# Four-layer hybrid network with sparse attention, convolution, pooling, recurrence and retention blocks

A Trainium2 kernel in Tile, and a series of changes to it. Each change is traced through the code, then its result is given.

Two Python generators, one per 128-row half of the sequence, each trace four layers, and `run` steps them alternately with program 1 four steps behind program 0. Each step takes a weight chunk, loaded by DMA and split into a high and a low part on ScalarE and VectorE, and accumulates three TensorE products per row block in a PSUM bank. Activations, norms, attention, convolution, pooling and the recurrence run between these steps on TensorE, ScalarE, VectorE and GpSimd. Temporaries come from tagged slots: nine `big`, eight `mid` and eight `small` in SBUF, and two `mm`, two `tr` and four `acc` banks in PSUM. Semaphore waits are derived from the recorded accesses of each tile, and a slot is reused once every access of its earlier tile is done.

## The inputs

The reference program's inputs, by name, type and shape:

~~~text
x: float32 [1, 256, 1024]
p: float32 [2, 1, 256, 256]
positions: int32 [1, 256]
norm_mix_pre: float32 [2, 1024]
w_in: float32 [2, 1024, 2640]
conv_dw: float32 [2, 31, 256]
conv_b: float32 [2, 256]
conv_ln_g: float32 [2, 256]
conv_ln_b: float32 [2, 256]
conv_pw: float32 [2, 256, 256]
pool_w: float32 [2, 4, 64, 64]
pool_scale: float32 [2, 256]
w_out: float32 [2, 1024, 1024]
norm_mix_post: float32 [2, 1024]
norm_mlp_pre: float32 [2, 1024]
w_up: float32 [2, 1024, 4096]
w_down: float32 [2, 4096, 1024]
norm_mlp_post: float32 [2, 1024]
ple_proj: float32 [2, 256, 1024]
ple_gate: float32 [2, 1024, 1024]
positions_2: int32 [256]
ffn1_pre_g_2: float32 [2, 1024]
ffn1_w_in_2: float32 [2, 1024, 5632]
ffn1_w_out_2: float32 [2, 2816, 1024]
ffn1_post_g_2: float32 [2, 1024]
mix_pre_g_2: float32 [2, 1024]
w_mix_in_2: float32 [2, 1024, 14336]
lru_conv_w_2: float32 [2, 4, 1024]
lru_conv_b_2: float32 [2, 1024]
lru_w_a_2: float32 [2, 16, 64, 64]
lru_b_a_2: float32 [2, 1024]
lru_w_x_2: float32 [2, 16, 64, 64]
lru_b_x_2: float32 [2, 1024]
lru_lambda_2: float32 [2, 1024]
w_lru_out_2: float32 [2, 1024, 1024]
w_ret_out_2: float32 [2, 2048, 1024]
sc_conv_w_2: float32 [2, 3, 1024]
w_sc_out_2: float32 [2, 1024, 1024]
w_mix_out_2: float32 [2, 1024, 1024]
mix_post_g_2: float32 [2, 1024]
ffn2_pre_g_2: float32 [2, 1024]
ffn2_w_in_2: float32 [2, 1024, 5632]
ffn2_w_out_2: float32 [2, 2816, 1024]
ffn2_post_g_2: float32 [2, 1024]
~~~

## The kernel

This version passes the check below. Parts that the changes do not touch are left out, as marked.

~~~python
from contextlib import ExitStack
import numpy as np
import concourse.bass as bass
import concourse.tile as tile
from concourse import mybir
from concourse.masks import make_identity
from concourse._compat import with_exitstack
F32 = mybir.dt.float32
F32R = mybir.dt.float32r
BF16 = mybir.dt.bfloat16
I32 = mybir.dt.int32
AF = mybir.ActivationFunctionType
ALU = mybir.AluOpType
AX = mybir.AxisListType
P = 128
D = 1024
SEQ = 256
KD = D // P
LAG = 4
SLOTS = 7
RAW = 4
BIG = 9
MID = 8
SMALL = 8
MP = 3
NEG = -1.0e30
GONE = -3.0e38
EPS = 1e-6
LN_EPS = 1e-5
WINDOWS = (2, 4, 8, 16)
CONV_K = 31
HIST = CONV_K - 1
DFF2 = 2816
GELU_C = 0.7978845608028654
MIX = {"xa": 0, "ya": 1024, "q": 2048, "k": 3072, "v": 4096, "g": 6144,
       "sb": 8192, "sc": 9216, "sh": 10240, "ga": 11264, "gb": 12288, "gc": 13312}
class Net:
    def __init__(self, ctx, tc, io, out):
        self.tc, self.nc, self.io, self.out = tc, tc.nc, io, out
        pool = lambda name, bufs, **k: ctx.enter_context(tc.tile_pool(name=name, bufs=bufs, **k))
        self.cp = pool("const", 1)
        self.raw_p = pool("raw", RAW)
        self.w_p = pool("w", SLOTS)
        self.x_p = pool("x", 3)
        self.wk = pool("work", 2)
        self.ps = pool("ps", 2, space=bass.MemoryType.PSUM)
        self.cache = {}
        self.pos = [0, 0]
        self.who = 0
        self.last = [None, None]
        self.shared = {}
    def tile(self, shape, tag, dtype=F32, bufs=2, pool=None):
        return (pool or self.wk).tile(shape, dtype, tag=tag, name=tag, bufs=bufs)
    def big(self, *shape):
        n = int(np.prod(shape))
        o = self.wk.tile([P, 1056], F32, tag="big", name="big", bufs=BIG)[:, :n]
        return o if len(shape) == 1 else self.shaped(o, shape)
    def mid(self, *shape):
        n = int(np.prod(shape))
        o = self.wk.tile([P, 512], F32, tag="mid", name="mid", bufs=MID)[:, :n]
        return o if len(shape) == 1 else self.shaped(o, shape)
    def small(self, *shape):
        n = int(np.prod(shape))
        o = self.wk.tile([P, 320], F32, tag="small", name="small", bufs=SMALL)[:, :n]
        return o if len(shape) == 1 else self.shaped(o, shape)
    @staticmethod
    def shaped(o, shape):
        names = "abcd"[:len(shape)]
        return o.rearrange("p (%s) -> p %s" % (" ".join(names), " ".join(names)), **dict(zip(names, shape)))
    def bank(self, tag):
        return self.ps.tile([P, 512], F32, tag=tag, name=tag, bufs={"mm": 2, "tr": 2, "acc": 4}[tag])
    def weights(self, t, load):
# ... lines 73 to 77 left out
        raw = self.raw_p.tile([P, 2, 512], F32, tag="raw", name="raw", bufs=RAW)
        hi = self.w_p.tile([P, 2, 512], F32R, tag="whi", name="whi", bufs=SLOTS)
        lo = self.w_p.tile([P, 2, 512], F32R, tag="wlo", name="wlo", bufs=SLOTS)
        width = load(raw)
        src = raw[:, :, :width]
        nc.scalar.activation(hi[:, :, :width], src, AF.Copy)
        nc.vector.tensor_sub(lo[:, :, :width], src, hi[:, :, :width].bitcast(F32))
        self.cache[i] = hi, lo
        return hi, lo
    def mm3(self, ps, lhs, k, rhs, j, width, start, stop):
        nc = self.nc
        xh, xl = lhs
        wh, wl = rhs
        o = ps[:, :width]
        nc.tensor.matmul(o, xh[:, k, :], wh[:, j, :width], start=start, stop=False)
        nc.tensor.matmul(o, xh[:, k, :], wl[:, j, :width], start=False, stop=False)
        self.last[self.who] = nc.tensor.matmul(o, xl[:, k, :], wh[:, j, :width], start=False, stop=stop)
    def cols(self, t, lhs, w, pieces, ps, ks=range(KD), first=True, last=True):
        ks = list(ks)
        c0, n = pieces[0]
        width = n * len(pieces)
        for c in range(0, len(ks), 2):
            k0 = ks[c]
            def load(raw):
                if len(pieces) == 1:
                    src = w[k0 * P:(k0 + 2) * P, c0:c0 + n].rearrange("(k p) c -> p k c", p=P)
                    self.nc.sync.dma_start(raw[:, :, :n], src)
                else:
                    step = pieces[1][0] - c0
                    for j in range(2):
                        src = w[(k0 + j) * P:(k0 + j + 1) * P, :].rearrange("p (s c) -> p s c", c=step)
                        self.nc.sync.dma_start(raw[:, j, :].rearrange("p (s c) -> p s c", s=2),
                                               src[:, c0 // step:c0 // step + 2, c0 % step:c0 % step + n])
                return width
            rhs = self.weights(t, load)
            for j in range(2):
                self.mm3(ps, lhs, k0 + j, rhs, j, width,
                         first and c + j == 0, last and c + j == len(ks) - 1)
            yield
    def rows(self, t, lhs, w, row0, nk, accs, first, last):
        for c in range(nk):
            def load(raw):
                self.nc.sync.dma_start(raw.rearrange("p h c -> p (h c)"),
                                       w[row0 + c * P:row0 + (c + 1) * P, :])
                return 512
            rhs = self.weights(t, load)
            for j in range(2):
                self.mm3(accs[j], lhs, c, rhs, j, 512, first and c == 0, last and c == nk - 1)
            yield
    def transpose(self, ps, j, src):
        self.nc.tensor.transpose(ps[:, j * P:(j + 1) * P], src, self.ident)
    def split(self, dst, k0, n, src):
        hi, lo = (d[:, k0:k0 + n, :] for d in dst)
        src = src.rearrange("p (k c) -> p k c", k=n)
        self.nc.scalar.activation(hi, src, AF.Copy)
        self.nc.vector.tensor_sub(lo, src, hi.bitcast(F32))
    def pair(self, n, tag, bufs):
        return (self.x_p.tile([P, n, P], F32R, tag=tag + "h", name=tag + "h", bufs=bufs),
                self.x_p.tile([P, n, P], F32R, tag=tag + "l", name=tag + "l", bufs=bufs))
    def turn(self, dst, k0, n, src):
        ps = self.bank("tr")
        for j in range(n):
            self.transpose(ps, j, src[:, j * P:(j + 1) * P])
        self.split(dst, k0, n, ps[:, :n * P])
    def turn_scaled(self, src, vec, c0):
        nc = self.nc
        dst = self.pair(KD, "x", 4)
# ... lines 145 to 156 left out
    def half_rsqrt(self, sums, n, eps, m=1):
        v = self.nc.vector
        s = lambda tag, dt=F32: self.tile([P, 4], tag, dt, bufs=4)[:, :m]
# ... lines 160 to 171 left out
    def sumsq(self, srcs):
        nc = self.nc
        ss = self.tile([P, 4], "ss", bufs=4)
        for j, src in enumerate(srcs):
            junk = self.tile([P, 1024], "junk", BF16, bufs=1)
            nc.scalar.activation(junk[:, :src.shape[-1]], src, AF.Square, accum_out=ss[:, j:j + 1])
        if len(srcs) == 2:
            nc.vector.tensor_add(ss[:, 2:3], ss[:, 0:1], ss[:, 1:2])
            return ss[:, 2:3]
        return ss[:, 0:1]
    def scaled(self, src, f, tag):
        o = self.tile([P, 1], tag, bufs=4)
        self.nc.vector.tensor_scalar(o, src, f, None, op0=ALU.mult)
        return o
    def pre_norm(self, t, vec, c0):
        h = self.h[t]
        x = self.turn_scaled(h, vec, c0)
        r = self.half_rsqrt(self.sumsq([h]), D, EPS)
        return x, r
    def add_normed(self, t, accs, gain, scale):
        nc, h = self.nc, self.h[t]
        r = self.half_rsqrt(self.sumsq(accs), D, EPS)
        for j in range(2):
            c = slice(512 * j, 512 * j + 512)
            tmp = self.mid(512)
            nc.vector.scalar_tensor_tensor(tmp, accs[j], r, gain[:, c], op0=ALU.mult, op1=ALU.mult)
            if scale == 1.0:
                nc.vector.tensor_add(h[:, c], tmp, h[:, c])
            else:
                nc.vector.scalar_tensor_tensor(h[:, c], tmp, scale, h[:, c], op0=ALU.mult, op1=ALU.add)
    def share(self, t, key, make):
        if t == 0:
            self.shared[key] = make()
        return self.shared[key]
    def gain(self, t, key, src):
        def make():
            g = self.big(D)
            self.nc.sync.dma_start(g, src.partition_broadcast(P))
            return g
        return self.share(t, key, make)
    def setup(self):
        nc, io, cp = self.nc, self.io, self.cp
        self.h = [cp.tile([P, D], F32, tag="h%d" % t, name="h%d" % t) for t in range(2)]
        for t in range(2):
            nc.scalar.dma_start(self.h[t], io["x"][t * P:(t + 1) * P, :])
        self.ident = cp.tile([P, P], F32, tag="ident", name="ident")
        make_identity(nc, self.ident)
        self.v1, self.v2 = [], []
        for l in range(2):
            a = cp.tile([P, 86], F32, tag="v1%d" % l, name="v1")
            nc.scalar.dma_start(a, io["vec1"][l])
            b = cp.tile([P, 112], F32, tag="v2%d" % l, name="v2")
            nc.scalar.dma_start(b, io["vec2"][l])
            self.v1.append(a)
            self.v2.append(b)
    def setup_next(self):
        nc, io, cp = self.nc, self.io, self.cp
        self.rope1 = [self.rope_table(io["positions"][t], io["freq"][0:8], 8, "ra%d" % t) for t in range(2)]
        self.rope2 = [self.rope_table(io["positions_2"][t], io["freq"][8:136], P, "rb%d" % t) for t in range(2)]
        self.causal = cp.tile([P, SEQ], F32, tag="causal", name="causal")
        nc.gpsimd.memset(self.causal, 0.0)
        nc.gpsimd.affine_select(self.causal[:, P:], self.causal[:, P:], pattern=[[-1, P]],
                                compare_op=ALU.is_ge, fill=NEG, base=0, channel_multiplier=1)
        self.poolw = cp.tile([P, 2, P], F32, tag="poolw", name="poolw")
        nc.gpsimd.memset(self.poolw, 0.0)
        self.cnt = cp.tile([P, 2, 16], F32, tag="cnt", name="cnt")
        nc.scalar.dma_start(self.cnt, io["pool_count"])
        self.decay = cp.tile([P, 4, 2, P], F32, tag="decay", name="decay")
        nc.scalar.dma_start(self.decay, io["decay"])
        self.hln = []
        for l in range(2):
            w = cp.tile([P, 4], F32, tag="hln%d" % l, name="hln")
            nc.vector.tensor_scalar(w, self.v1[l][:, 18:22], 0.5, None, op0=ALU.mult)
            self.hln.append(w)
    def setup_late(self):
        nc, cp = self.nc, self.cp
        self.lam = []
        for l in range(2):
            w = cp.tile([P, KD], F32, tag="lam%d" % l, name="lam")
            lam = self.v2[l][:, 80:88]
            m = self.small(KD)
            e = self.small(KD)
            q = self.small(KD)
            nc.vector.tensor_scalar(m, lam, -1.0, None, op0=ALU.mult)
            nc.vector.tensor_tensor(e, lam, m, op=ALU.min)
            nc.scalar.activation(e, e, AF.Exp)
            nc.vector.tensor_scalar(q, e, 1.0, None, op0=ALU.add)
            nc.scalar.activation(w, q, AF.Ln)
            d = self.small(KD)
            nc.vector.tensor_scalar(d, q, -1.0, None, op0=ALU.add)
            nc.vector.tensor_sub(d, e, d)
            nc.vector.reciprocal(q, q)
            nc.vector.tensor_mul(d, d, q)
            nc.vector.tensor_add(w, w, d)
            nc.vector.tensor_scalar(m, m, 0.0, None, op0=ALU.max)
            nc.vector.tensor_add(w, w, m)
            nc.vector.tensor_scalar(w, w, -2.0, None, op0=ALU.mult)
            self.lam.append(w)
        self.hb = []
        for l in range(2):
            w = cp.tile([P, 16], F32, tag="hb%d" % l, name="hb")
            nc.vector.tensor_scalar(w, self.v2[l][:, 64:80], 0.5, None, op0=ALU.mult)
            self.hb.append(w)
    def rope_table(self, pos, freq, n, tag):
        nc, cp = self.nc, self.cp
        pi_i = self.tile([P, 1], "rp_i", I32, bufs=2)
        nc.scalar.dma_start(pi_i, pos)
        pf = self.tile([P, 1], "rp_f", bufs=2)
        nc.vector.tensor_copy(pf, pi_i)
        a = self.small(P)[:, :n]
        k = self.small(P)[:, :n]
        nc.scalar.dma_start(a, freq.partition_broadcast(P))
        nc.vector.tensor_scalar(a, a, pf, None, op0=ALU.mult)
        nc.vector.tensor_scalar(k, a, float(1.0 / (2.0 * np.pi)), 12582912.0, op0=ALU.mult, op1=ALU.add)
        nc.vector.tensor_scalar(k, k, -12582912.0, None, op0=ALU.add)
        c1 = 6.28125
        c2 = float(np.float32(np.round((2.0 * np.pi - c1) * 2.0 ** 20) / 2.0 ** 20))
        c3 = float(2.0 * np.pi - c1 - c2)
        for c in (c1, c2, c3):
            nc.vector.scalar_tensor_tensor(a, k, -c, a, op0=ALU.mult, op1=ALU.add)
        lim = float(np.nextafter(np.float32(np.pi), np.float32(0)))
        nc.vector.tensor_scalar(a, a, lim, -lim, op0=ALU.min, op1=ALU.max)
        cos = cp.tile([P, n], F32, tag=tag + "c", name=tag + "c")
        sin = cp.tile([P, n], F32, tag=tag + "s", name=tag + "s")
        nc.scalar.activation(sin, a, AF.Sin)
        nc.vector.tensor_scalar(k, a, -1.0, None, op0=ALU.mult)
        nc.vector.tensor_tensor(a, a, k, op=ALU.max)
        nc.vector.tensor_scalar(a, a, -1.0, float(np.pi / 2), op0=ALU.mult, op1=ALU.add)
        nc.scalar.activation(cos, a, AF.Sin)
        return cos, sin
    def block1(self, t, l):
# ... lines 303 to 305 left out
        kT = self.share(t, ("kT", l), lambda: self.tile([P, SEQ], "kT", bufs=1))
        kiT = self.share(t, ("kiT", l), lambda: self.tile([P, SEQ], "kiT", bufs=1))
        vv = self.share(t, ("v", l), lambda: self.tile([P, 2, P], "vv", bufs=1))
        mine = slice(t * P, (t + 1) * P)
        x, r = self.pre_norm(t, vec, 0)
        hr = self.scaled(r, 0.5, "hr")
        qT = self.mid(4, P)
        qiT = self.big(8, P)
        y = self.pair(KD, "x", 4)
        ps = self.bank("mm")
        yield from self.cols(t, x, w_in, [(1872, 512)], ps)
        a = self.small(256)
        th = self.small(256)
        nc.scalar.activation(a, ps[:, :256], AF.Copy, scale=hr)
        nc.scalar.activation(th, ps[:, 256:], AF.Tanh, scale=hr)
        nc.vector.scalar_tensor_tensor(a, th, 1.0, a, op0=ALU.add, op1=ALU.mult)
        conv = self.conv_branch(t, l, a)
        ps = self.bank("mm")
        yield from self.cols(t, x, w_in, [(2384, 256)], ps)
        a = self.small(256)
        nc.scalar.activation(a, ps[:, :256], AF.Copy, scale=r)
        self.pool_branch(t, l, a, y)
        S = (t + 1) * P
# ... lines 329 to 332 left out
        wi = self.tile([P, 16], "wi", bufs=2)
# ... lines 334 to 341 left out
        nc.vector.tensor_copy(kiT[:, mine], tr[:, :P])
        nc.scalar.copy(qiT[:, 6:8, :].rearrange("p a b -> p (a b)"), tr[:, P:3 * P])
        self.score_index(t, 3, wi, qiT, kiT, idx, True)
        ps = self.bank("mm")
        yield from self.cols(t, x, w_in, [(512, 512)], ps)
        u = self.mid(512)
        nc.scalar.activation(u, ps, AF.Copy, scale=r)
        self.rotate(t, u[:, 256:512], 4)
        self.rotate(t, u[:, 0:128], 2)
        nc.scalar.copy(vv[:, t, :], u[:, 128:256])
        tr = self.bank("tr")
        for j, c in enumerate((256, 384, 0)):
            self.transpose(tr, j, u[:, c:c + P])
        nc.scalar.copy(qiT[:, 0:2, :].rearrange("p a b -> p (a b)"), tr[:, :2 * P])
        nc.vector.tensor_copy(kT[:, mine], tr[:, 2 * P:3 * P])
        self.score_index(t, 0, wi, qiT, kiT, idx, False)
        ps = self.bank("mm")
        yield from self.cols(t, x, w_in, [(1024, 512)], ps)
# ... lines 360 to 363 left out
        for j in range(4):
            self.transpose(tr, j, u[:, j * P:(j + 1) * P])
        nc.scalar.copy(qiT[:, 2:6, :].rearrange("p a b -> p (a b)"), tr)
        self.score_index(t, 1, wi, qiT, kiT, idx, False)
        self.score_index(t, 2, wi, qiT, kiT, idx, False)
        self.select(t, idx)
        self.conv_finish(t, l, *conv, y)
        ps = self.bank("mm")
        yield from self.cols(t, x, w_in, [(0, 512)], ps)
        u = self.mid(512)
        nc.scalar.activation(u.rearrange("p (g k d) -> p k g d", g=4, k=2),
                             ps.rearrange("p (k g d) -> p k g d", g=4, k=2), AF.Copy, scale=r)
        self.rotate(t, u, 8)
        tr = self.bank("tr")
        for j in range(4):
            self.transpose(tr, j, u[:, j * P:(j + 1) * P])
        nc.scalar.copy(qT.rearrange("p a b -> p (a b)"), tr)
        self.attention(t, idx, qT, kT, vv, y)
        pe = self.small(256)
        nc.sync.dma_start(pe, io["p"][l, t * P:(t + 1) * P, :])
        pT = self.pair(4, "m", MP)
        self.turn(pT, 0, 2, pe)
        accs = [self.bank("mm"), self.bank("mm")]
        yield from self.rows(t, pT, io["ple_proj"][l], 0, 2, accs, True, True)
        ple = self.big(D)
        for j in range(2):
            nc.scalar.activation(ple[:, 512 * j:512 * j + 512], accs[j], AF.Copy, scale=0.5)
        g = self.gain(t, ("mixpost", l), io["norm_mix_post"][l])
        accs = [self.bank("acc"), self.bank("acc")]
        for ks, first in ((range(4, 8), True), (range(4), False)):
            for j in range(2):
                yield from self.cols(t, y, io["w_out"][l], [(512 * j, 512)], accs[j], ks, first, not first)
        self.add_normed(t, accs, g, 1.0)
        x, r = self.pre_norm(t, vec, 8)
        g = self.gain(t, ("mlppost", l), io["norm_mlp_post"][l])
        accs = [self.bank("acc"), self.bank("acc")]
# ... lines 400 to 425 left out
    def rotate(self, t, u, n):
        v = self.nc.vector
        hv = u.rearrange("p (h d) -> p h d", d=64)
        x1, x2 = hv[:, :, 0:8], hv[:, :, 8:16]
        cos, sin = (c[:, None, :].to_broadcast([P, n, 8]) for c in self.rope1[t])
        s = lambda tag: self.tile([P, 8, 8], tag, bufs=1)[:, :n, :]
        a, b, c, d = s("ro_a"), s("ro_b"), s("ro_c"), s("ro_d")
        v.tensor_mul(a, x1, cos)
        v.tensor_mul(b, x2, sin)
        v.tensor_mul(c, x2, cos)
        v.tensor_mul(d, x1, sin)
        v.tensor_sub(x1, a, b)
        v.tensor_add(x2, c, d)
    def score_index(self, t, jj, wi, qiT, kiT, idx, first):
        nc = self.nc
        S = (t + 1) * P
        banks = [self.bank("acc") for _ in range(2)]
        for i in range(2):
            for e in range(2):
                q = slice(64 * e, 64 * e + 64)
                nc.tensor.matmul(banks[e][:, i * S:(i + 1) * S], qiT[q, 2 * jj + i, :], kiT[q, :S],
                                 start=True, stop=True)
        for e in range(2):
            rl = self.mid(512)
            nc.scalar.activation(rl[:, :2 * S], banks[e][:, :2 * S], AF.Relu)
            for i in range(2):
                hd = 4 * jj + 2 * i + e
                before = self.causal[:, P - t * P:SEQ] if first and e == i == 0 else idx
                nc.vector.scalar_tensor_tensor(idx, rl[:, i * S:(i + 1) * S], wi[:, hd:hd + 1], before,
                                               op0=ALU.mult, op1=ALU.add)
    def select(self, t, idx):
        nc = self.nc
        for j in range(8):
            m8 = self.tile([P, 8], "m8", bufs=2)
            nc.vector.max(m8, idx)
            nc.vector.match_replace(idx, m8, idx, GONE)
        nc.vector.tensor_scalar(idx, idx, -2.0e38, NEG, op0=ALU.is_gt, op1=ALU.mult)
        last = idx[:, t * P:(t + 1) * P]
        nc.vector.tensor_add(last, last, self.causal[:, P:])
    def attention(self, t, idx, qT, kT, vv, y):
        nc = self.nc
        S = (t + 1) * P
        nt = t + 1
        sc = [self.big(2, 2, SEQ) for _ in range(2)]
        mx = self.tile([P, 4, 2], "mx", bufs=2)
        for gg in range(2):
            banks = [self.bank("acc") for _ in range(2)]
            for i in range(2):
                for e in range(2):
                    q = slice(64 * e, 64 * e + 64)
                    nc.tensor.matmul(banks[e][:, i * S:(i + 1) * S], qT[q, 2 * gg + i, :], kT[q, :S],
                                     start=True, stop=True)
            for e in range(2):
                for i in range(2):
                    nc.vector.tensor_tensor_reduce(
                        sc[gg][:, i, e, :S], banks[e][:, i * S:(i + 1) * S], idx, scale=1.0, scalar=GONE,
                        op0=ALU.add, op1=ALU.max, accum_out=mx[:, 2 * gg + i, e:e + 1])
        nm = self.tile([P, 4, 2], "nm", bufs=2)
        nc.vector.tensor_scalar(nm, mx, -0.125, None, op0=ALU.mult)
        sm = self.tile([P, 4, 2], "sm", bufs=2)
        pT = [self.big(4, 2, P) for _ in range(2)]
        per = 4 // nt
        tr = None
        for i in range(8):
            e, g = divmod(i, 4)
            s = sc[g // 2][:, g % 2, e, :S]
            nc.scalar.activation(s, s, AF.Exp, scale=0.125, bias=nm[:, g, e:e + 1],
                                 accum_out=sm[:, g, e:e + 1])
            if i % per == 0:
                tr = self.bank("tr")
            for b in range(nt):
                self.transpose(tr, (i % per) * nt + b, s[:, b * P:(b + 1) * P])
            if i % per == per - 1:
                dst = pT[i // 4][:, (i - per + 1) % 4:i % 4 + 1, :nt, :]
                src = tr.rearrange("p (a b c) -> p a b c", a=per, b=nt)
                if (i // per) % 2:
                    nc.vector.tensor_copy(dst, src)
                else:
                    nc.scalar.copy(dst, src)
        nc.vector.reciprocal(sm, sm)
        po = self.bank("acc")
        for i in range(8):
            e = i // 4
            for b in range(nt):
                nc.tensor.matmul(po[:, 64 * i:64 * i + 64], pT[e][:, i % 4, b, :], vv[:, b, 64 * e:64 * e + 64],
                                 start=(b == 0), stop=(b == nt - 1))
        o = self.mid(512)
        nc.vector.tensor_mul(o.rearrange("p (e g d) -> p e g d", e=2, g=4),
                             po.rearrange("p (e g d) -> p e g d", e=2, g=4),
                             sm.rearrange("p g e -> p e g")[:, :, :, None].to_broadcast([P, 2, 4, 64]))
        self.turn(y, 0, 4, o)
    def conv_branch(self, t, l, a):
        nc, io = self.nc, self.io
        vec = self.v1[l]
        pw = self.share(t, ("pw", l), lambda: self.mid(2, 256))
        if t == 0:
            nc.sync.dma_start(pw, io["conv_pw"][l].rearrange("(k p) c -> p k c", p=P))
        buf = self.small(2, HIST + P)
        if t == 0:
            nc.vector.memset(buf[:, :, :HIST], 0.0)
            self.shared[("cvb", l)] = buf
        else:
            nc.vector.tensor_copy(buf[:, :, :HIST], self.shared[("cvb", l)][:, :, P:])
        tr = self.bank("tr")
        for j in range(2):
            self.transpose(tr, j, a[:, j * P:(j + 1) * P])
        nc.scalar.copy(buf[:, :, HIST:], tr[:, :2 * P].rearrange("p (k c) -> p k c", k=2))
        c = self.small(2, P)
        w = vec[:, 24 + CONV_K:24 + 2 * CONV_K]
        nc.vector.tensor_scalar(c[:, 1, :], buf[:, 1, 0:P], w[:, 0:1], vec[:, 17:18], op0=ALU.mult, op1=ALU.add)
        for k in range(1, CONV_K):
            nc.vector.scalar_tensor_tensor(c[:, 1, :], buf[:, 1, k:k + P], w[:, k:k + 1], c[:, 1, :],
                                           op0=ALU.mult, op1=ALU.add)
        w = vec[:, 24:24 + CONV_K]
        nc.gpsimd.tensor_scalar(c[:, 0, :], buf[:, 0, 0:P], w[:, 0:1], vec[:, 16:17], op0=ALU.mult, op1=ALU.add)
        for k in range(1, CONV_K):
            part = self.tile([P, P], "part", bufs=2)
            nc.gpsimd.tensor_mul(part, buf[:, 0, k:k + P], w[:, k:k + 1].to_broadcast([P, P]))
            nc.gpsimd.tensor_add(c[:, 0, :], c[:, 0, :], part)
        return c, pw
    def conv_finish(self, t, l, c, pw, y):
        nc, vec = self.nc, self.v1[l]
        tr = self.bank("tr")
        with self.tc.issue_after(self.last[t].ins):
            for j in range(2):
                self.transpose(tr, j, c[:, j, :])
        st = self.tile([P, 6], "bns", bufs=2)
        mv = self.tile([P, 2], "bna", bufs=2)
        nc.vector.bn_stats(st, tr[:, :256])
        nc.vector.bn_aggr(mv, st)
        r = self.half_rsqrt(mv[:, 1:2], 1.0, LN_EPS)
        n = self.small(256)
        nc.vector.tensor_scalar(n, tr[:, :256], mv[:, 0:1], r, op0=ALU.subtract, op1=ALU.mult)
        tr = self.bank("tr")
        z = self.small(2, P)
        th = self.small(2, P)
        hl = self.hln[l]
        for j in range(2):
            self.transpose(tr, j, n[:, j * P:(j + 1) * P])
        for j in range(2):
            src = tr[:, j * P:(j + 1) * P]
            nc.scalar.activation(z[:, j, :], src, AF.Identity, scale=hl[:, j:j + 1], bias=hl[:, 2 + j:3 + j])
        nc.scalar.activation(th, z, AF.Tanh)
        nc.vector.scalar_tensor_tensor(z, th, 1.0, z, op0=ALU.add, op1=ALU.mult)
        ps = self.bank("tr")
        for d in range(2):
            for k in range(2):
                nc.tensor.matmul(ps[:, d * P:(d + 1) * P], pw[:, k, d * P:(d + 1) * P], z[:, k, :],
                                 start=(k == 0), stop=(k == 1))
        self.split(y, 4, 2, ps[:, :2 * P])
    def pool_branch(self, t, l, a, y):
        nc, io = self.nc, self.io
        vec = self.v1[l]
        if t == 0:
            src = io["pool_w"][l].rearrange("(a b) c d -> b c a d", b=2)
            for b in range(2):
                nc.sync.dma_start(self.poolw[64 * b:64 * b + 64, :, 64 * b:64 * b + 64], src[b])
        W = 16 + P
        buf = self.small(2, W)
        if t == 0:
            nc.vector.memset(buf[:, :, :16], 0.0)
            self.shared[("plb", l)] = buf
        else:
            nc.vector.tensor_copy(buf[:, :, :16], self.shared[("plb", l)][:, :, P:])
        tr = self.bank("tr")
        for j in range(2):
            self.transpose(tr, j, a[:, j * P:(j + 1) * P])
        nc.scalar.copy(buf[:, :, 16:], tr[:, :2 * P].rearrange("p (k c) -> p k c", k=2))
        s2 = self.small(2, W)
        s4 = self.small(2, W)
        s8 = self.small(W)
        g = nc.vector
        g.tensor_add(s2[:, :, 1:], buf[:, :, 1:], buf[:, :, :W - 1])
        g.tensor_add(s4[:, :, 3:], s2[:, :, 3:], s2[:, :, 1:W - 2])
        g.tensor_add(s8[:, 7:], s4[:, 1, 7:], s4[:, 1, 3:W - 4])
        win = self.small(2, P)
        g.tensor_copy(win[0:64, 0, :], s2[0:64, 0, 16:])
        g.tensor_copy(win[64:, 0, :], s4[64:, 0, 16:])
# ... lines 604 to 606 left out
        for j in range(2):
            c = self.cnt[:, j, 15:16]
            nc.vector.scalar_tensor_tensor(m[:, j, :], win[:, j, :], c, buf[:, j, 16:],
                                           op0=ALU.mult, op1=ALU.subtract)
        if t == 0:
# ... lines 612 to 622 left out
    def swiglu(self, t, l, name, c0):
# ... lines 624 to 627 left out
        hrr = self.tile([P, 1], "hrr", bufs=4)
# ... lines 629 to 648 left out
    def gate_half(self, t, x, hr, w, name, j, th):
        ps = self.bank("mm")
        yield from self.cols(t, x, w, [(MIX[name] + 512 * j, 512)], ps)
        self.nc.scalar.activation(th[:, 512 * j:512 * j + 512], ps, AF.Tanh, scale=hr)
    def gated(self, th, accs, mix, first):
        nc = self.nc
        for j in range(2):
            c = slice(512 * j, 512 * j + 512)
            if first:
                nc.vector.scalar_tensor_tensor(mix[:, c], th[:, c], 1.0, accs[j], op0=ALU.add, op1=ALU.mult)
            else:
                nc.vector.scalar_tensor_tensor(th[:, c], th[:, c], 1.0, accs[j], op0=ALU.add, op1=ALU.mult)
                nc.vector.tensor_add(mix[:, c], mix[:, c], th[:, c])
    def mixer(self, t, l):
        nc, io = self.nc, self.io
        vec = self.v2[l]
        w = io["w_mix_in_2"][l]
        if t == 0:
            self.lru_w = {}
            for n in ("a", "x"):
                self.lru_w[n] = self.big(KD, P)
                nc.gpsimd.memset(self.lru_w[n], 0.0)
                src = io["lru_w_%s_2" % n][l].rearrange("(a b) i j -> b i a j", b=2)
                for b in range(2):
                    nc.sync.dma_start(self.lru_w[n][64 * b:64 * b + 64, :, 64 * b:64 * b + 64], src[b])
        x, r = self.pre_norm(t, vec, 8)
        hr = self.scaled(r, 0.5, "hr")
        rr = self.tile([P, 1], "rr", bufs=4)
        nc.vector.tensor_mul(rr, r, r)
        mix = self.big(D)
        W = 3 + P
        buf = self.big(KD, W)
        for j in range(2):
            ps = self.bank("mm")
            yield from self.cols(t, x, w, [(MIX["xa"] + 512 * j, 512)], ps)
            s = self.mid(512)
            nc.scalar.activation(s, ps, AF.Copy, scale=r)
            tr = self.bank("tr")
            for i in range(4):
                self.transpose(tr, i, s[:, i * P:(i + 1) * P])
            nc.scalar.copy(buf[:, 4 * j:4 * j + 4, 3:], tr.rearrange("p (k c) -> p k c", k=4))
        if t == 0:
            nc.vector.memset(buf[:, :, :3], 0.0)
            self.shared[("xa", l)] = buf
        else:
            nc.vector.tensor_copy(buf[:, :, :3], self.shared[("xa", l)][:, :, P:])
        ha = self.recurrence(t, l, buf)
        y = self.pair(KD, "x", 4)
        for j in range(2):
            ps = self.bank("mm")
# ... lines 699 to 701 left out
            nc.scalar.activation(v, ps, AF.Copy, scale=r)
            nc.scalar.activation(z, ps, AF.Square, scale=r)
            nc.vector.tensor_scalar(z, z, 0.044715, 1.0, op0=ALU.mult, op1=ALU.add)
            nc.vector.tensor_mul(z, z, v)
            nc.scalar.activation(z, z, AF.Tanh, scale=GELU_C)
# ... lines 707 to 742 left out
        W = 2 + P
        sbuf = self.big(KD, W)
        for j in range(4):
            ps = self.bank("mm")
            yield from self.cols(t, x, w, [(MIX["sc"] + 256 * j, 256), (MIX["sh"] + 256 * j, 256)], ps)
            s = self.small(256)
            nc.scalar.activation(s, ps[:, :256], AF.Copy, scale=rr)
            nc.vector.tensor_mul(s, s, ps[:, 256:])
            tr = self.bank("tr")
            for i in range(2):
                self.transpose(tr, i, s[:, i * P:(i + 1) * P])
            nc.scalar.copy(sbuf[:, 2 * j:2 * j + 2, 2:], tr[:, :256].rearrange("p (k c) -> p k c", k=2))
        if t == 0:
            nc.vector.memset(sbuf[:, :, :2], 0.0)
            self.shared[("sc", l)] = sbuf
        else:
            nc.vector.tensor_copy(sbuf[:, :, :2], self.shared[("sc", l)][:, :, P:])
        th = self.big(D)
        for j in range(2):
            yield from self.gate_half(t, x, hr, w, "gb", j, th)
        yield from self.rows(t, todo, io["w_ret_out_2"][l], 1536, 4, obs, False, True)
        self.gated(th, obs, mix, False)
        cv = self.big(KD, P)
        for k in range(KD):
            wk = vec[:, 88 + 3 * k:91 + 3 * k]
            nc.scalar.activation(cv[:, k, :], sbuf[:, k, 0:P], AF.Copy, scale=wk[:, 0:1])
            for i in (1, 2):
                nc.vector.scalar_tensor_tensor(cv[:, k, :], sbuf[:, k, i:i + P], wk[:, i:i + 1], cv[:, k, :],
                                               op0=ALU.mult, op1=ALU.add)
        y = self.pair(KD, "x", 4)
        for j in range(2):
            ps = self.bank("mm")
# ... lines 775 to 801 left out
    def recurrence(self, t, l, buf):
# ... lines 803 to 806 left out
        for k in range(KD):
            wk = vec[:, 24 + 4 * k:28 + 4 * k]
            nc.scalar.activation(xc[:, k, :], buf[:, k, 0:P], AF.Identity, scale=wk[:, 0:1], bias=vec[:, 56 + k:57 + k])
            for i in (1, 2, 3):
                nc.vector.scalar_tensor_tensor(xc[:, k, :], buf[:, k, i:i + P], wk[:, i:i + 1], xc[:, k, :],
                                               op0=ALU.mult, op1=ALU.add)
        a, c, ix = big(), big(), big()
        for half in range(2):
            pr, pi = self.bank("tr"), self.bank("tr")
            for j in range(4):
                k = 4 * half + j
                nc.tensor.matmul(pr[:, j * P:(j + 1) * P], self.lru_w["a"][:, k, :], xc[:, k, :], start=True, stop=True)
                nc.tensor.matmul(pi[:, j * P:(j + 1) * P], self.lru_w["x"][:, k, :], xc[:, k, :], start=True, stop=True)
            for j in range(4):
                k = 4 * half + j
                nc.scalar.activation(a[:, k, :], pr[:, j * P:(j + 1) * P], AF.Tanh, scale=0.5, bias=hb[:, k:k + 1])
                nc.scalar.activation(ix[:, k, :], pi[:, j * P:(j + 1) * P], AF.Tanh, scale=0.5, bias=hb[:, 8 + k:9 + k])
        v = nc.vector
        v.scalar_tensor_tensor(a, a, 1.0, lam[:, :, None].to_broadcast([P, KD, P]), op0=ALU.add, op1=ALU.mult)
        nc.scalar.activation(c, a, AF.Exp, scale=0.25)
        nc.scalar.activation(a, a, AF.Tanh, scale=2.0)
        for _ in range(3):
            nc.scalar.activation(c, c, AF.Square)
        v.scalar_tensor_tensor(ix, ix, 1.0, xc, op0=ALU.add, op1=ALU.mult)
        q = xc
        nc.scalar.activation(q, c, AF.Square)
        v.scalar_tensor_tensor(a, q, 1.0, a, op0=ALU.add, op1=ALU.mult)
        nc.scalar.activation(a, a, AF.Sqrt, scale=-0.25)
        v.tensor_mul(ix, ix, a)
        ha = xc
        for k in range(KD):
            init = 0.0 if t == 0 else self.shared[("ha", l)][:, k:k + 1]
            v.tensor_tensor_scan(ha[:, k, :], c[:, k, :], ix[:, k, :], init, op0=ALU.mult, op1=ALU.add)
        if t == 0:
            keep = self.tile([P, KD], "hlast", bufs=2)
            v.tensor_copy(keep, ha[:, :, P - 1])
            self.shared[("ha", l)] = keep
        return ha
    def ret_scores(self, t, l, hd, r, ps):
        nc = self.nc
# ... lines 847 to 871 left out
    def ret_out(self, t, l, hd, hr, sT, g):
        nc = self.nc
        po = self.bank("mm")
        for i in range(t + 1):
            nc.tensor.matmul(po, sT[:, i, :], self.shared[("rv", l, hd, t - i)], start=(i == 0), stop=(i == t))
        rs = self.half_rsqrt(self.sumsq([po]), 512, EPS)
        sc = self.tile([P, 1], "rsc", bufs=2)
        nc.vector.tensor_mul(sc, rs, hr)
        nc.vector.scalar_tensor_tensor(g, po, sc, g, op0=ALU.mult, op1=ALU.mult)
        m = self.pair(4, "m", MP)
        self.turn(m, 0, 4, g)
        return m
    def program(self, t, layers):
        for b, l in layers:
            if b == 1:
                yield from self.block1(t, l)
            else:
                yield from self.swiglu(t, l, "ffn1", 0)
                yield from self.mixer(t, l)
                yield from self.swiglu(t, l, "ffn2", 16)
        self.nc.scalar.dma_start(self.out[t * P:(t + 1) * P, :], self.h[t])
    def run(self, layers):
        self.setup()
        progs = [self.program(t, layers) for t in range(2)]
        done = [0, 0]
        late = True
        live = [True, True]
        while any(live):
            if done == [2, 0]:
                self.setup_next()
            if late and (done[0] == 200 or not live[0]):
                late = False
                self.setup_late()
            for t in range(2):
                if not live[t] or (t == 1 and live[0] and done[0] - done[1] <= LAG):
                    continue
                self.who = t
                try:
                    next(progs[t])
                    done[t] += 1
                except StopIteration:
                    live[t] = False
LAYERS = ((1, 0), (1, 1), (2, 0), (2, 1))
@with_exitstack
def build(ctx, tc, io, out, layers=LAYERS):
    Net(ctx, tc, io, out).run(layers)
_BIG = ["w_in", "conv_pw", "pool_w", "w_out", "norm_mix_post", "w_up", "w_down", "norm_mlp_post",
# ... lines 919 to 956 left out
def kernel(**inputs):
    import concourse.bacc as bacc
    from concourse.bass_utils import run_bass_kernel_spmd
    nc = bacc.Bacc("TRN2", target_bir_lowering=False, num_devices=1)
    arrays = _pack(inputs)
    io = {k: nc.dram_tensor(k, v.shape, mybir.dt.from_np(v.dtype), kind="ExternalInput").ap()
          for k, v in arrays.items()}
    out = nc.dram_tensor("out", (SEQ, D), F32, kind="ExternalOutput").ap()
    with tile.TileContext(nc) as tc:
        build(tc, io, out)
    r = run_bass_kernel_spmd(nc, [arrays], core_ids=[0])
    return r.results[0]["out"].reshape(1, SEQ, D)
~~~

## The check

Each version is built for the chip and then run in the instruction-level simulator with its race detector on. The run must end, and the outputs must be finite and agree with the reference within bounds. A version can fail by a data race (a PSUM bank conflict among them), a semaphore race, a deadlock, NaN or inf, wrong values, a read of memory that it has not written, or a refusal by the build. The simulator fills memory that was never written with NaN and refuses most reads of bytes that still belong to an earlier tile. Tile gives a tile its slot at its first write; tiles of one tag take their slots in the order in which the code first writes them, while other ready work may be reordered; a deadlock over slots is found when the kernel is built.

## Change 1, to the kernel above

~~~diff
--- before.py
+++ after.py
@@ -579,11 +579,11 @@
         if t == 0:
             src = io["pool_w"][l].rearrange("(a b) c d -> b c a d", b=2)
             for b in range(2):
-                nc.sync.dma_start(self.poolw[64 * b:64 * b + 64, :, 64 * b:64 * b + 64], src[b])
+                nc.gpsimd.dma_start(self.poolw[64 * b:64 * b + 64, :, 64 * b:64 * b + 64], src[b])
         W = 16 + P
         buf = self.small(2, W)
         if t == 0:
-            nc.vector.memset(buf[:, :, :16], 0.0)
+            nc.gpsimd.memset(buf[:, :, :16], 0.0)
             self.shared[("plb", l)] = buf
         else:
             nc.vector.tensor_copy(buf[:, :, :16], self.shared[("plb", l)][:, :, P:])
~~~

The change moves the `poolw` weight loads and the zeroing of the first 16 columns of `buf` in `pool_branch` from the sync queue and VectorE to GpSimd. Two things are to be checked: whether each `poolw` load is ordered after its memset and the previous layer's reads, and whether `buf` takes its `small` slot without waiting on work queued behind its memset on GpSimd.

`nc.gpsimd.memset(self.poolw, 0.0)` stands in `setup_next`, traced at `done == [2, 0]`, before program 0's third step. `pool_branch` with `t == 0` comes in its ninth, after two `cols` calls of four yields. A shared queue does not by itself order the load after these accesses: the Trainium skill's "GPSIMD Engine Reference" says consecutive Pool instructions are no barrier between the cores. The recorded accesses of `poolw` do it. Each load overlaps the memset, so it waits for that write. Program 1 runs its layer-0 branch when `done[0]` is 13, while the layer-1 load follows at least thirty yields after the layer-0 one. Every layer-0 access is thus recorded first, and the load waits on it.

The memset is the first write of `buf`. Among the printed `small` tiles before it, those with a reader still to come are the convolution's `buf`, `c` and this branch's `a`: three of eight slots. Every other tile is released by lines earlier in the code. Ahead on GpSimd stand the 61 convolution operations, which do not use this `buf`. ScalarE fills columns from 16 on, and the first `tensor_add` waits for both writers.

Verdict: it passes the check.

Result: the version passed the check.

## Change 2, to the kernel above

~~~diff
--- before.py
+++ after.py
@@ -594,7 +594,7 @@
         s2 = self.small(2, W)
         s4 = self.small(2, W)
         s8 = self.small(W)
-        g = nc.vector
+        g = nc.gpsimd
         g.tensor_add(s2[:, :, 1:], buf[:, :, 1:], buf[:, :, :W - 1])
         g.tensor_add(s4[:, :, 3:], s2[:, :, 3:], s2[:, :, 1:W - 2])
         g.tensor_add(s8[:, 7:], s4[:, 1, 7:], s4[:, 1, 3:W - 4])
@@ -670,7 +670,7 @@
                 nc.gpsimd.memset(self.lru_w[n], 0.0)
                 src = io["lru_w_%s_2" % n][l].rearrange("(a b) i j -> b i a j", b=2)
                 for b in range(2):
-                    nc.sync.dma_start(self.lru_w[n][64 * b:64 * b + 64, :, 64 * b:64 * b + 64], src[b])
+                    nc.gpsimd.dma_start(self.lru_w[n][64 * b:64 * b + 64, :, 64 * b:64 * b + 64], src[b])
         x, r = self.pre_norm(t, vec, 8)
         hr = self.scaled(r, 0.5, "hr")
         rr = self.tile([P, 1], "rr", bufs=4)
@@ -688,7 +688,7 @@
                 self.transpose(tr, i, s[:, i * P:(i + 1) * P])
             nc.scalar.copy(buf[:, 4 * j:4 * j + 4, 3:], tr.rearrange("p (k c) -> p k c", k=4))
         if t == 0:
-            nc.vector.memset(buf[:, :, :3], 0.0)
+            nc.gpsimd.memset(buf[:, :, :3], 0.0)
             self.shared[("xa", l)] = buf
         else:
             nc.vector.tensor_copy(buf[:, :, :3], self.shared[("xa", l)][:, :, P:])
~~~

The change moves the windowed sums of `pool_branch`, the `lru_w` block loads and the zeroing of `buf` history in `mixer` to GpSimd. Two things are to be checked: whether every operand of the `g` operations is in SBUF and gets its `small` slot without a circular wait, and whether the `lru_w` loads land after the memset and before the `recurrence` matmuls.

`buf`, `s2`, `s4`, `s8` and `win` all come from `self.small`, in the SBUF pool `work`; the PSUM bank `tr` is read by `nc.scalar.copy`. That suits GpSimd, which has no path to PSUM (the Trainium skill, "PSUM — Partial Sum Buffer"). `s2` is written from column 1, `s4` reads it from 1 and is written from 3, and `s8` reads `s4` from 3, so these lines read no unwritten column. When `win` is first written for `t == 0`, the convolution's `buf`, `c`, `buf`, `s2`, `s4` and `s8` may still be read. For `t == 1` they are the `c` of both programs, program 0's `idx`, `buf`, `s2`, `s4` and `s8`. Six tiles are held at `t == 0` and seven at `t == 1`, `win` is the seventh or the eighth of eight, and other older tiles are released by earlier lines.

`nc.gpsimd.memset(self.lru_w[n], 0.0)` covers 1024 columns, and the two loads per `n` overwrite 64-row blocks of it, so each waits for the memset. The matmuls on `self.lru_w["a"][:, k, :]` and `["x"]` are traced later and wait for the loads. The history memset writes columns 0 to 2, ScalarE the rest, and `recurrence` waits for both.

Verdict: it passes the check.

Result: the version passed the check.

## Change 3, to the kernel above

~~~diff
--- before.py
+++ after.py
@@ -272,10 +272,15 @@
             w = cp.tile([P, 16], F32, tag="hb%d" % l, name="hb")
             nc.vector.tensor_scalar(w, self.v2[l][:, 64:80], 0.5, None, op0=ALU.mult)
             self.hb.append(w)
+        self.hln = []
+        for l in range(2):
+            w = cp.tile([P, 4], F32, tag="hln%d" % l, name="hln")
+            nc.vector.tensor_scalar(w, self.v1[l][:, 18:22], 0.5, None, op0=ALU.mult)
+            self.hln.append(w)
     def rope_table(self, pos, freq, n, tag):
         nc, cp = self.nc, self.cp
         pi_i = self.tile([P, 1], "rp_i", I32, bufs=2)
-        nc.scalar.dma_start(pi_i, pos)
+        nc.gpsimd.dma_start(pi_i, pos)
         pf = self.tile([P, 1], "rp_f", bufs=2)
         nc.vector.tensor_copy(pf, pi_i)
         a = self.small(P)[:, :n]
~~~

The change builds the `hln` tiles a second time in `setup_late`, under the same tags, and moves the position load in `rope_table` to the GpSimd queue. Two things are to be checked: whether every access to the first `hln` tiles precedes the second tiles' first write so their single slots are released, and whether `pi_i` has landed before `tensor_copy` reads it.

Tags `hln0` and `hln1` have one slot each in the `const` pool. The reader is `hl = self.hln[l]` in `conv_finish`, whose two ScalarE activations take scale and bias from it. `setup_late` rebinds `self.hln` to a new list, so instructions traced before that use the first tiles and those traced after use the second. The first tile's release depends on its VectorE write and those ScalarE reads, all earlier in the code. For its slot the second `tensor_scalar` waits for them alone, and nothing they need stands behind it. The flag `late` lets this happen once. Both builds compute 0.5 times `self.v1[l][:, 18:22]`, so a `conv_finish` on either side reads equal values.

`pi_i` is written by the load and read by `nc.vector.tensor_copy(pf, pi_i)`, a read after a write on one tile. VectorE therefore waits for the full increment of 16, which the Trainium skill ("DMA: Bandwidth & Descriptors") gives as the sign that all data landed. Tag `rp_i` has two slots for four calls: the third load waits for the first call's `tensor_copy`, traced earlier, which needs nothing from the third call.

Verdict: it passes the check.

Result: the version passed the check.

## Change 4, on top of change 3

~~~diff
--- before.py
+++ after.py
@@ -285,7 +285,7 @@
         nc.vector.tensor_copy(pf, pi_i)
         a = self.small(P)[:, :n]
         k = self.small(P)[:, :n]
-        nc.scalar.dma_start(a, freq.partition_broadcast(P))
+        nc.gpsimd.dma_start(a, freq.partition_broadcast(P))
         nc.vector.tensor_scalar(a, a, pf, None, op0=ALU.mult)
         nc.vector.tensor_scalar(k, a, float(1.0 / (2.0 * np.pi)), 12582912.0, op0=ALU.mult, op1=ALU.add)
         nc.vector.tensor_scalar(k, k, -12582912.0, None, op0=ALU.add)
@@ -324,7 +324,7 @@
         nc.scalar.activation(a, ps[:, :256], AF.Copy, scale=hr)
         nc.scalar.activation(th, ps[:, 256:], AF.Tanh, scale=hr)
         nc.vector.scalar_tensor_tensor(a, th, 1.0, a, op0=ALU.add, op1=ALU.mult)
-        conv = self.conv_branch(t, l, a)
+        self.conv_branch(t, l, a, y)
         ps = self.bank("mm")
         yield from self.cols(t, x, w_in, [(2384, 256)], ps)
         a = self.small(256)
@@ -353,7 +353,7 @@
         nc.scalar.activation(u, ps, AF.Copy, scale=r)
         self.rotate(t, u[:, 256:512], 4)
         self.rotate(t, u[:, 0:128], 2)
-        nc.scalar.copy(vv[:, t, :], u[:, 128:256])
+        nc.gpsimd.tensor_copy(vv[:, t, :], u[:, 128:256])
         tr = self.bank("tr")
         for j, c in enumerate((256, 384, 0)):
             self.transpose(tr, j, u[:, c:c + P])
@@ -372,7 +372,6 @@
         self.score_index(t, 1, wi, qiT, kiT, idx, False)
         self.score_index(t, 2, wi, qiT, kiT, idx, False)
         self.select(t, idx)
-        self.conv_finish(t, l, *conv, y)
         ps = self.bank("mm")
         yield from self.cols(t, x, w_in, [(0, 512)], ps)
         u = self.mid(512)
@@ -385,7 +384,7 @@
         nc.scalar.copy(qT.rearrange("p a b -> p (a b)"), tr)
         self.attention(t, idx, qT, kT, vv, y)
         pe = self.small(256)
-        nc.sync.dma_start(pe, io["p"][l, t * P:(t + 1) * P, :])
+        nc.gpsimd.dma_start(pe, io["p"][l, t * P:(t + 1) * P, :])
         pT = self.pair(4, "m", MP)
         self.turn(pT, 0, 2, pe)
         accs = [self.bank("mm"), self.bank("mm")]
@@ -519,15 +518,15 @@
                              po.rearrange("p (e g d) -> p e g d", e=2, g=4),
                              sm.rearrange("p g e -> p e g")[:, :, :, None].to_broadcast([P, 2, 4, 64]))
         self.turn(y, 0, 4, o)
-    def conv_branch(self, t, l, a):
+    def conv_branch(self, t, l, a, y):
         nc, io = self.nc, self.io
         vec = self.v1[l]
         pw = self.share(t, ("pw", l), lambda: self.mid(2, 256))
         if t == 0:
-            nc.sync.dma_start(pw, io["conv_pw"][l].rearrange("(k p) c -> p k c", p=P))
+            nc.gpsimd.dma_start(pw, io["conv_pw"][l].rearrange("(k p) c -> p k c", p=P))
         buf = self.small(2, HIST + P)
         if t == 0:
-            nc.vector.memset(buf[:, :, :HIST], 0.0)
+            nc.gpsimd.memset(buf[:, :, :HIST], 0.0)
             self.shared[("cvb", l)] = buf
         else:
             nc.vector.tensor_copy(buf[:, :, :HIST], self.shared[("cvb", l)][:, :, P:])
@@ -547,13 +546,9 @@
             part = self.tile([P, P], "part", bufs=2)
             nc.gpsimd.tensor_mul(part, buf[:, 0, k:k + P], w[:, k:k + 1].to_broadcast([P, P]))
             nc.gpsimd.tensor_add(c[:, 0, :], c[:, 0, :], part)
-        return c, pw
-    def conv_finish(self, t, l, c, pw, y):
-        nc, vec = self.nc, self.v1[l]
         tr = self.bank("tr")
-        with self.tc.issue_after(self.last[t].ins):
-            for j in range(2):
-                self.transpose(tr, j, c[:, j, :])
+        for j in range(2):
+            self.transpose(tr, j, c[:, j, :])
         st = self.tile([P, 6], "bns", bufs=2)
         mv = self.tile([P, 2], "bna", bufs=2)
         nc.vector.bn_stats(st, tr[:, :256])
@@ -584,11 +579,11 @@
         if t == 0:
             src = io["pool_w"][l].rearrange("(a b) c d -> b c a d", b=2)
             for b in range(2):
-                nc.sync.dma_start(self.poolw[64 * b:64 * b + 64, :, 64 * b:64 * b + 64], src[b])
+                nc.gpsimd.dma_start(self.poolw[64 * b:64 * b + 64, :, 64 * b:64 * b + 64], src[b])
         W = 16 + P
         buf = self.small(2, W)
         if t == 0:
-            nc.vector.memset(buf[:, :, :16], 0.0)
+            nc.gpsimd.memset(buf[:, :, :16], 0.0)
             self.shared[("plb", l)] = buf
         else:
             nc.vector.tensor_copy(buf[:, :, :16], self.shared[("plb", l)][:, :, P:])
~~~

The change folds `conv_finish` into `conv_branch`, drops its `issue_after`, and moves several loads, memsets and the `vv` copy to GpSimd. Two things are to be checked: whether the `small` and `tr` slots taken by the merged branch are freed without waiting on work queued behind them, and whether the transposes of `c` stay ordered after its GpSimd and VectorE chains without `issue_after`.

`conv_branch` has no yield and takes four `tr` banks from two slots: transposes of `a`, of `c`, of `n`, then the `pw` matmuls. The third needs the first, emptied by `nc.scalar.copy(buf[:, :, HIST:], ...)`. The fourth needs the second, emptied by `bn_stats` and the `tensor_scalar` that writes `n`. Both readers stand earlier in the code. Of the printed `small` tiles, `c` and `n` are last read by their transposes, so when `th` is written only `z` and one history `buf` kept for program 1 are still held, the convolution's for `t == 0` and program 0's pooling one for `t == 1`: three of eight with `th`. The GpSimd memset of `buf` waits only for tiles whose accesses are traced before it.

`c[:, 0, :]` ends with GpSimd's `tensor_add` at `k` = 30, and `c[:, 1, :]` with VectorE's `scalar_tensor_tensor` at `k` = 30. Each transpose reads its half and so waits on that last write; `issue_after` added only a NoSync ordering edge on TensorE. `self.split(y, 4, 2, ps[:, :2 * P])` still fills blocks 4 and 5 before `w_out` reads `range(4, 8)`. The `vv` copy reads `u[:, 128:256]` in SBUF, columns outside both `rotate` slices, and the attention matmuls wait for it.

Verdict: it passes the check.

Result: the version passed the check.

## Change 5, on top of change 4

~~~diff
--- before.py
+++ after.py
@@ -46,8 +46,6 @@
         self.ps = pool("ps", 2, space=bass.MemoryType.PSUM)
         self.cache = {}
         self.pos = [0, 0]
-        self.who = 0
-        self.last = [None, None]
         self.shared = {}
     def tile(self, shape, tag, dtype=F32, bufs=2, pool=None):
         return (pool or self.wk).tile(shape, dtype, tag=tag, name=tag, bufs=bufs)
@@ -91,7 +89,7 @@
         o = ps[:, :width]
         nc.tensor.matmul(o, xh[:, k, :], wh[:, j, :width], start=start, stop=False)
         nc.tensor.matmul(o, xh[:, k, :], wl[:, j, :width], start=False, stop=False)
-        self.last[self.who] = nc.tensor.matmul(o, xl[:, k, :], wh[:, j, :width], start=False, stop=stop)
+        nc.tensor.matmul(o, xl[:, k, :], wh[:, j, :width], start=False, stop=stop)
     def cols(self, t, lhs, w, pieces, ps, ks=range(KD), first=True, last=True):
         ks = list(ks)
         c0, n = pieces[0]
@@ -206,7 +204,7 @@
     def gain(self, t, key, src):
         def make():
             g = self.big(D)
-            self.nc.sync.dma_start(g, src.partition_broadcast(P))
+            self.nc.gpsimd.dma_start(g, src.partition_broadcast(P))
             return g
         return self.share(t, key, make)
     def setup(self):
@@ -224,10 +222,6 @@
             nc.scalar.dma_start(b, io["vec2"][l])
             self.v1.append(a)
             self.v2.append(b)
-    def setup_next(self):
-        nc, io, cp = self.nc, self.io, self.cp
-        self.rope1 = [self.rope_table(io["positions"][t], io["freq"][0:8], 8, "ra%d" % t) for t in range(2)]
-        self.rope2 = [self.rope_table(io["positions_2"][t], io["freq"][8:136], P, "rb%d" % t) for t in range(2)]
         self.causal = cp.tile([P, SEQ], F32, tag="causal", name="causal")
         nc.gpsimd.memset(self.causal, 0.0)
         nc.gpsimd.affine_select(self.causal[:, P:], self.causal[:, P:], pattern=[[-1, P]],
@@ -235,16 +229,11 @@
         self.poolw = cp.tile([P, 2, P], F32, tag="poolw", name="poolw")
         nc.gpsimd.memset(self.poolw, 0.0)
         self.cnt = cp.tile([P, 2, 16], F32, tag="cnt", name="cnt")
-        nc.scalar.dma_start(self.cnt, io["pool_count"])
+        nc.gpsimd.dma_start(self.cnt, io["pool_count"])
         self.decay = cp.tile([P, 4, 2, P], F32, tag="decay", name="decay")
-        nc.scalar.dma_start(self.decay, io["decay"])
-        self.hln = []
-        for l in range(2):
-            w = cp.tile([P, 4], F32, tag="hln%d" % l, name="hln")
-            nc.vector.tensor_scalar(w, self.v1[l][:, 18:22], 0.5, None, op0=ALU.mult)
-            self.hln.append(w)
-    def setup_late(self):
-        nc, cp = self.nc, self.cp
+        nc.gpsimd.dma_start(self.decay, io["decay"])
+        self.rope1 = [self.rope_table(io["positions"][t], io["freq"][0:8], 8, "ra%d" % t) for t in range(2)]
+        self.rope2 = [self.rope_table(io["positions_2"][t], io["freq"][8:136], P, "rb%d" % t) for t in range(2)]
         self.lam = []
         for l in range(2):
             w = cp.tile([P, KD], F32, tag="lam%d" % l, name="lam")
@@ -594,7 +583,7 @@
         s2 = self.small(2, W)
         s4 = self.small(2, W)
         s8 = self.small(W)
-        g = nc.vector
+        g = nc.gpsimd
         g.tensor_add(s2[:, :, 1:], buf[:, :, 1:], buf[:, :, :W - 1])
         g.tensor_add(s4[:, :, 3:], s2[:, :, 3:], s2[:, :, 1:W - 2])
         g.tensor_add(s8[:, 7:], s4[:, 1, 7:], s4[:, 1, 3:W - 4])
@@ -670,7 +659,7 @@
                 nc.gpsimd.memset(self.lru_w[n], 0.0)
                 src = io["lru_w_%s_2" % n][l].rearrange("(a b) i j -> b i a j", b=2)
                 for b in range(2):
-                    nc.sync.dma_start(self.lru_w[n][64 * b:64 * b + 64, :, 64 * b:64 * b + 64], src[b])
+                    nc.gpsimd.dma_start(self.lru_w[n][64 * b:64 * b + 64, :, 64 * b:64 * b + 64], src[b])
         x, r = self.pre_norm(t, vec, 8)
         hr = self.scaled(r, 0.5, "hr")
         rr = self.tile([P, 1], "rr", bufs=4)
@@ -688,7 +677,7 @@
                 self.transpose(tr, i, s[:, i * P:(i + 1) * P])
             nc.scalar.copy(buf[:, 4 * j:4 * j + 4, 3:], tr.rearrange("p (k c) -> p k c", k=4))
         if t == 0:
-            nc.vector.memset(buf[:, :, :3], 0.0)
+            nc.gpsimd.memset(buf[:, :, :3], 0.0)
             self.shared[("xa", l)] = buf
         else:
             nc.vector.tensor_copy(buf[:, :, :3], self.shared[("xa", l)][:, :, P:])
@@ -752,11 +741,6 @@
             for i in range(2):
                 self.transpose(tr, i, s[:, i * P:(i + 1) * P])
             nc.scalar.copy(sbuf[:, 2 * j:2 * j + 2, 2:], tr[:, :256].rearrange("p (k c) -> p k c", k=2))
-        if t == 0:
-            nc.vector.memset(sbuf[:, :, :2], 0.0)
-            self.shared[("sc", l)] = sbuf
-        else:
-            nc.vector.tensor_copy(sbuf[:, :, :2], self.shared[("sc", l)][:, :, P:])
         th = self.big(D)
         for j in range(2):
             yield from self.gate_half(t, x, hr, w, "gb", j, th)
@@ -821,17 +805,14 @@
                 k = 4 * half + j
                 nc.scalar.activation(a[:, k, :], pr[:, j * P:(j + 1) * P], AF.Tanh, scale=0.5, bias=hb[:, k:k + 1])
                 nc.scalar.activation(ix[:, k, :], pi[:, j * P:(j + 1) * P], AF.Tanh, scale=0.5, bias=hb[:, 8 + k:9 + k])
+                nc.scalar.activation(a[:, k, :], a[:, k, :], AF.Tanh, scale=lam[:, k:k + 1], bias=lam[:, k:k + 1])
         v = nc.vector
-        v.scalar_tensor_tensor(a, a, 1.0, lam[:, :, None].to_broadcast([P, KD, P]), op0=ALU.add, op1=ALU.mult)
-        nc.scalar.activation(c, a, AF.Exp, scale=0.25)
-        nc.scalar.activation(a, a, AF.Tanh, scale=2.0)
-        for _ in range(3):
-            nc.scalar.activation(c, c, AF.Square)
         v.scalar_tensor_tensor(ix, ix, 1.0, xc, op0=ALU.add, op1=ALU.mult)
-        q = xc
-        nc.scalar.activation(q, c, AF.Square)
-        v.scalar_tensor_tensor(a, q, 1.0, a, op0=ALU.add, op1=ALU.mult)
-        nc.scalar.activation(a, a, AF.Sqrt, scale=-0.25)
+        v.tensor_scalar(c, a, -1.0, 1.0, op0=ALU.mult, op1=ALU.add)
+        v.reciprocal(c, c)
+        v.tensor_mul(ix, ix, c)
+        v.scalar_tensor_tensor(c, a, 1.0, c, op0=ALU.add, op1=ALU.mult)
+        nc.scalar.activation(a, a, AF.Sqrt, scale=-1.0)
         v.tensor_mul(ix, ix, a)
         ha = xc
         for k in range(KD):
@@ -894,18 +875,11 @@
         self.setup()
         progs = [self.program(t, layers) for t in range(2)]
         done = [0, 0]
-        late = True
         live = [True, True]
         while any(live):
-            if done == [2, 0]:
-                self.setup_next()
-            if late and (done[0] == 200 or not live[0]):
-                late = False
-                self.setup_late()
             for t in range(2):
                 if not live[t] or (t == 1 and live[0] and done[0] - done[1] <= LAG):
                     continue
-                self.who = t
                 try:
                     next(progs[t])
                     done[t] += 1
~~~

The change merges all setup into `setup`, moves more work to GpSimd, rewrites the `recurrence` gate arithmetic and removes the block that fills `sbuf[:, :, :2]`. Two things are to be checked: whether `c` and `ix` entering `tensor_tensor_scan` equal the earlier decay and scaled input, and whether `sbuf[:, :, :2]` holds zeros or the first tile's last columns when `cv` reads it.

In `recurrence` let A = `lam` · (1 + the gate's tanh). The earlier lines give `c` = exp(2A) and scale `ix` by 0.5·sqrt(1 − exp(4A)). The new activation, with `lam` as scale and bias, leaves T = tanh(A) in `a`. Then `c` becomes (1 + T)/(1 − T), which is exp(2A), and `ix` is multiplied by sqrt(−T)/(1 − T), which equals the earlier factor. `lam` is at most 0, so T lies in (−1, 0] and the root is real. The scan receives the same operands up to rounding.

`sbuf = self.big(KD, W)` has `W` = 130 columns per block. Its remaining writer is `nc.scalar.copy(sbuf[:, 2 * j:2 * j + 2, 2:], ...)`, which over four `j` fills columns 2 to 129 of all eight blocks. The `cv` loop opens with an activation on `sbuf[:, k, 0:P]`, columns 0 to 127. For `t == 0`, `k` = 0 it reads columns 0 and 1, which this tile never wrote. With nine `big` slots and at least six `big` tiles per `block1` pass, those bytes are an earlier tile's. The read is refused; on a chip stale values would enter the convolution as history.

Verdict: it reads memory that it has not written, or goes out of bounds.

Result: the version read memory that it had not written, or went out of bounds.

~~~text
RuntimeError: Attempt to read data for sbuf tensor big_11487 (id: 2262) accessed memory that's potentially conflicting with
  - big_9151 (line 54, id: 1842)
~~~

## Change 6, on top of change 4

~~~diff
--- before.py
+++ after.py
@@ -206,7 +206,7 @@
     def gain(self, t, key, src):
         def make():
             g = self.big(D)
-            self.nc.sync.dma_start(g, src.partition_broadcast(P))
+            self.nc.gpsimd.dma_start(g, src.partition_broadcast(P))
             return g
         return self.share(t, key, make)
     def setup(self):
@@ -224,10 +224,6 @@
             nc.scalar.dma_start(b, io["vec2"][l])
             self.v1.append(a)
             self.v2.append(b)
-    def setup_next(self):
-        nc, io, cp = self.nc, self.io, self.cp
-        self.rope1 = [self.rope_table(io["positions"][t], io["freq"][0:8], 8, "ra%d" % t) for t in range(2)]
-        self.rope2 = [self.rope_table(io["positions_2"][t], io["freq"][8:136], P, "rb%d" % t) for t in range(2)]
         self.causal = cp.tile([P, SEQ], F32, tag="causal", name="causal")
         nc.gpsimd.memset(self.causal, 0.0)
         nc.gpsimd.affine_select(self.causal[:, P:], self.causal[:, P:], pattern=[[-1, P]],
@@ -235,16 +231,11 @@
         self.poolw = cp.tile([P, 2, P], F32, tag="poolw", name="poolw")
         nc.gpsimd.memset(self.poolw, 0.0)
         self.cnt = cp.tile([P, 2, 16], F32, tag="cnt", name="cnt")
-        nc.scalar.dma_start(self.cnt, io["pool_count"])
+        nc.gpsimd.dma_start(self.cnt, io["pool_count"])
         self.decay = cp.tile([P, 4, 2, P], F32, tag="decay", name="decay")
-        nc.scalar.dma_start(self.decay, io["decay"])
-        self.hln = []
-        for l in range(2):
-            w = cp.tile([P, 4], F32, tag="hln%d" % l, name="hln")
-            nc.vector.tensor_scalar(w, self.v1[l][:, 18:22], 0.5, None, op0=ALU.mult)
-            self.hln.append(w)
-    def setup_late(self):
-        nc, cp = self.nc, self.cp
+        nc.gpsimd.dma_start(self.decay, io["decay"])
+        self.rope1 = [self.rope_table(io["positions"][t], io["freq"][0:8], 8, "ra%d" % t) for t in range(2)]
+        self.rope2 = [self.rope_table(io["positions_2"][t], io["freq"][8:136], P, "rb%d" % t) for t in range(2)]
         self.lam = []
         for l in range(2):
             w = cp.tile([P, KD], F32, tag="lam%d" % l, name="lam")
@@ -594,7 +585,7 @@
         s2 = self.small(2, W)
         s4 = self.small(2, W)
         s8 = self.small(W)
-        g = nc.vector
+        g = nc.gpsimd
         g.tensor_add(s2[:, :, 1:], buf[:, :, 1:], buf[:, :, :W - 1])
         g.tensor_add(s4[:, :, 3:], s2[:, :, 3:], s2[:, :, 1:W - 2])
         g.tensor_add(s8[:, 7:], s4[:, 1, 7:], s4[:, 1, 3:W - 4])
@@ -670,7 +661,7 @@
                 nc.gpsimd.memset(self.lru_w[n], 0.0)
                 src = io["lru_w_%s_2" % n][l].rearrange("(a b) i j -> b i a j", b=2)
                 for b in range(2):
-                    nc.sync.dma_start(self.lru_w[n][64 * b:64 * b + 64, :, 64 * b:64 * b + 64], src[b])
+                    nc.gpsimd.dma_start(self.lru_w[n][64 * b:64 * b + 64, :, 64 * b:64 * b + 64], src[b])
         x, r = self.pre_norm(t, vec, 8)
         hr = self.scaled(r, 0.5, "hr")
         rr = self.tile([P, 1], "rr", bufs=4)
@@ -688,7 +679,7 @@
                 self.transpose(tr, i, s[:, i * P:(i + 1) * P])
             nc.scalar.copy(buf[:, 4 * j:4 * j + 4, 3:], tr.rearrange("p (k c) -> p k c", k=4))
         if t == 0:
-            nc.vector.memset(buf[:, :, :3], 0.0)
+            nc.gpsimd.memset(buf[:, :, :3], 0.0)
             self.shared[("xa", l)] = buf
         else:
             nc.vector.tensor_copy(buf[:, :, :3], self.shared[("xa", l)][:, :, P:])
@@ -753,7 +744,7 @@
                 self.transpose(tr, i, s[:, i * P:(i + 1) * P])
             nc.scalar.copy(sbuf[:, 2 * j:2 * j + 2, 2:], tr[:, :256].rearrange("p (k c) -> p k c", k=2))
         if t == 0:
-            nc.vector.memset(sbuf[:, :, :2], 0.0)
+            nc.gpsimd.memset(sbuf[:, :, :2], 0.0)
             self.shared[("sc", l)] = sbuf
         else:
             nc.vector.tensor_copy(sbuf[:, :, :2], self.shared[("sc", l)][:, :, P:])
@@ -894,18 +885,11 @@
         self.setup()
         progs = [self.program(t, layers) for t in range(2)]
         done = [0, 0]
-        late = True
         live = [True, True]
         while any(live):
-            if done == [2, 0]:
-                self.setup_next()
-            if late and (done[0] == 200 or not live[0]):
-                late = False
-                self.setup_late()
             for t in range(2):
                 if not live[t] or (t == 1 and live[0] and done[0] - done[1] <= LAG):
                     continue
-                self.who = t
                 try:
                     next(progs[t])
                     done[t] += 1
~~~

The change merges `setup_next` and `setup_late` into `setup`, moves more loads, memsets and the pooling sums to GpSimd, and stops updating `who` in `run`. Two things are to be checked: whether no remaining code depends on `last` being kept per program, and whether tiles first written on GpSimd get their `big` and `small` slots without waiting on work queued behind them.

`mm3` still runs `self.last[self.who] = nc.tensor.matmul(...)`, with `self.who = 0` from `__init__`. Entry 0 thus gets the latest matmul of either program, and entry 1 stays `None`. The assignment is Python bookkeeping and emits no instruction. The edge made from it was `issue_after(self.last[t].ins)`, which the version it starts from has dropped. There the transposes of `c` sit in `conv_branch` and wait on the last GpSimd and VectorE writes of `c`.

`gain` loads a `big` tile on GpSimd. At `mixpost` one printed `big` tile, `ple`, is held for later lines. At `mlppost`, eight steps on, program 1 is four steps into its `w_out` work, so both `ple` tiles and the first gain are held: three of nine. In `pool_branch` at `t == 0`, `win` is written while the convolution's `buf`, `buf`, `s2`, `s4` and `s8` are held, the sixth of eight. At `t == 1` the convolution's `buf` is no longer held. Program 0's `idx` is held there, and all other tiles are released by earlier lines. In the code the ScalarE copies write `buf` and `sbuf` in `mixer` first, and the moved memsets there fill the remaining columns.

Verdict: it passes the check.

Result: the version passed the check.
